# A change to a kernel

A Trainium2 kernel in Tile for eight cores. Each change is traced through the code before it is run; then its result is given, and at the end why.

## The inputs

From the reference program:

~~~python
D_MODEL = 1024
BATCH = 1
SEQ = 512
DEPTH = 1
NSA_HEADS = 16
NSA_KV_GROUPS = 4
NSA_Q_PER_GROUP = NSA_HEADS // NSA_KV_GROUPS
NSA_HEAD_DIM = 64
CMP_BLOCK = 32
CMP_STRIDE = 16
CMP_HIDDEN = 4 * NSA_HEAD_DIM
SEL_BLOCK = 64
SEL_TOPK = 8
WINDOW = 512
Q_BLOCK = 64
SSM_D_INNER = 2 * D_MODEL
SSM_HEAD_DIM = 64
SSM_HEADS = SSM_D_INNER // SSM_HEAD_DIM
SSM_GROUPS = 4
SSM_STATE = 128
SSM_CONV = 4
SSM_CHUNK = 128
FFN_HIDDEN = 2816
FFN_CONV = 3
Q_W = NSA_HEADS * NSA_HEAD_DIM
KV_W = NSA_KV_GROUPS * NSA_HEAD_DIM
NSA_GATE_W = 3 * NSA_HEADS
SSM_BC_W = SSM_GROUPS * SSM_STATE
SSM_XBC_W = SSM_D_INNER + 2 * SSM_BC_W
IN_SIZES = (Q_W, KV_W, KV_W, KV_W, KV_W, KV_W, KV_W, NSA_GATE_W, SSM_D_INNER, SSM_XBC_W, SSM_HEADS, D_MODEL, D_MODEL)
IN_W = Q_W + 6 * KV_W + NSA_GATE_W + SSM_D_INNER + SSM_XBC_W + SSM_HEADS + 2 * D_MODEL
EPS = 1e-6
NEG_INF = -1e30
kernel_name = 'hybrid_nsa_ssd_convglu_block'
~~~

The reference program's inputs, by name, type and shape, before any split over the cores:

~~~text
x: bfloat16 [1, 512, 1024]
norm1_w: bfloat16 [1, 1024]
w_in: bfloat16 [1, 1024, 9808]
nsa_q_gain: bfloat16 [1, 64]
nsa_k_gain: bfloat16 [1, 3, 64]
cmp_pe_k: bfloat16 [1, 32, 64]
cmp_pe_v: bfloat16 [1, 32, 64]
cmp_wk1: bfloat16 [1, 2048, 256]
cmp_wk2: bfloat16 [1, 256, 64]
cmp_wv1: bfloat16 [1, 2048, 256]
cmp_wv2: bfloat16 [1, 256, 64]
ssm_conv_w: bfloat16 [1, 4, 3072]
ssm_conv_b: bfloat16 [1, 3072]
ssm_dt_bias: bfloat16 [1, 32]
ssm_a_log: bfloat16 [1, 32]
ssm_d: bfloat16 [1, 32]
ssm_norm_w: bfloat16 [1, 2048]
w_proj_a: bfloat16 [1, 1024, 1024]
w_proj_b: bfloat16 [1, 2048, 1024]
w_out: bfloat16 [1, 1024, 1024]
norm2_w: bfloat16 [1, 1024]
ffn_w_up: bfloat16 [1, 1024, 5632]
ffn_conv_w: bfloat16 [1, 3, 5632]
ffn_conv_b: bfloat16 [1, 5632]
ffn_w_down: bfloat16 [1, 2816, 1024]
~~~

## The kernel

This version passes the check below. Parts that the changes do not touch are left out, as marked.

~~~python
import numpy as np
import ml_dtypes
import concourse.bass as bass
from concourse import mybir
from concourse.kernels.custom_comms.mesh import tile_mesh_allgather_device, tile_mesh_alltoall_device
BF = mybir.dt.bfloat16
F32 = mybir.dt.float32
AF = mybir.ActivationFunctionType
ALU = mybir.AluOpType
AX = mybir.AxisListType
NEG = -1e30
EPS = 1e-6
def input_shard_spec():
    return {}
def _consts():
    bf = ml_dtypes.bfloat16
    i = np.arange(128)
    ident = np.eye(128)
    m1 = np.where(i[None, :] > i[:, None], NEG, 0.0)
    tgt = (i[:, None] > i[None, :]).astype(float)
    tle = (i[:, None] <= i[None, :]).astype(float)
    ones = np.ones((128, 128))
# ... lines 23 to 50 left out
def kernel(tc, ins, outs):
# ... lines 52 to 54 left out
    sy = nc.sync
    V, A, PE, PL = nc.vector, nc.scalar, nc.tensor, nc.gpsimd
    SET_LN = "natural_log_exp_and_others"
    bigc, cm2c, kaugc, slqc, slac = _consts()
    bigd = nc.inline_tensor(bigc, name="c_big")
    cm2d = nc.inline_tensor(cm2c, name="c_cm2")
    kaugd = nc.inline_tensor(kaugc, name="c_kaug")
    slqd = nc.inline_tensor(slqc, name="c_slq")
    slad = nc.inline_tensor(slac, name="c_sla")
    w_in = ins["w_in"][0]
    def a2a(dst, src):
        tile_mesh_alltoall_device(tc, dst, src, "R p S f -> S p R f", replica_groups=G8)
    def ag(dst, src):
        tile_mesh_allgather_device(tc, dst, src, "R p f -> S p R f", replica_groups=G8)
    with ExitStack() as st:
        st.enter_context(tc.manual_schedule(engines={mybir.EngineType.Activation}))
        sb = st.enter_context(tc.tile_pool(name="sb", bufs=1, side="left"))
        e1, e2 = ExitStack(), ExitStack()
        pe1 = e1.enter_context(tc.tile_pool(name="e1", bufs=1, side="left", reuse_waits="tile"))
        pe2 = e2.enter_context(tc.tile_pool(name="e2", bufs=1, side="right", reuse_waits="tile"))
        wk = e2.enter_context(tc.tile_pool(name="wk", bufs=2, side="right", reuse_waits="tile"))
        psA = st.enter_context(tc.tile_pool(name="psA", bufs=6, space=bass.MemoryType.PSUM))
        psB = st.enter_context(tc.tile_pool(name="psB", bufs=2, space=bass.MemoryType.PSUM))
        def T(shape, dt, name):
            return sb.tile(shape, dt, name=name)
        def T1(shape, dt, name):
            return pe1.tile(shape, dt, name=name)
        def T2(shape, dt, name):
            return pe2.tile(shape, dt, name=name)
        def bank(pool=psA, tag="bk"):
            return pool.tile([128, 512], F32, name="bk", tag=tag)
        xt = T1([128, 4, 1024], BF, "xt")
        xs_ap = ins["x"][0].rearrange("(t p) d -> p t d", p=128)
        for t in range(4):
            (A if t % 2 else sy).dma_start(out=xt[:, t, :], in_=xs_ap[:, t, :])
        cb = T([128, 7 * 128], BF, "cb")
        A.dma_start(out=cb[:], in_=bigd[:, :])
        ident, m1, tgt, tle, ones, bd, cm1 = [cb[:, 128 * i:128 * i + 128] for i in range(7)]
        PM = T([128, 128], BF, "PM")
        PL.memset(PM[:], 0.0)
        R = {"n1w": 0, "kg": 8, "qg": 9, "pe": 10}
        PC = T([5, 512], BF, "PC")
        A.dma_start(out=PM[0:8, :], in_=ins["norm1_w"][0].rearrange("(k p) -> k p", p=128))
        psp = sy.partition_id()
        par = psp & 1
        grp2 = psp & 6
        def wload(name, segs, eng=sy):
            n = sum(s[1] for s in segs)
            w = T1([128, 8, n], BF, name)
            o = 0
            for off, c in segs:
                eng.dma_start(out=w[:, :, o:o + c],
                              in_=w_in[:, bass.ds(off, c)].rearrange("(k p) c -> p k c", p=128))
                o += c
            return w
        wxs = wload("wxs", [(psp * 256 + 4656, 256)])
        wB = wload("wB", [(grp2 * 64 + 6704, 128)])
        wC = wload("wC", [(grp2 * 64 + 7216, 128)])
        cwv, cbv = ins["ssm_conv_w"][0], ins["ssm_conv_b"]
        for src, r, n in ((cwv, 0, 4), (cbv, 4, 1)):
            sy.dma_start(out=PC[r:r + n, 0:256], in_=src[:, bass.ds(psp * 256, 256)])
            sy.dma_start(out=PC[r:r + n, 256:512].rearrange("r (a c) -> r a c", a=2),
                         in_=src[:, 2048:3072].rearrange("r (a c) -> r a c", a=2)[:, :, bass.ds(grp2 * 64, 128)])
        wv = wload("wv", [(grp2 * 32 + 1792, 64), (grp2 * 32 + 2304, 64), (psp * 6 + 2560, 6), (psp * 4 + 7728, 4)])
        dtb = T([128, 12], BF, "dtb")
        for i, nm in enumerate(("ssm_dt_bias", "ssm_a_log", "ssm_d")):
            sy.dma_start(out=dtb[:, 4 * i:4 * i + 4], in_=ins[nm][0:1, bass.ds(psp * 4, 4)].broadcast_to([128, 4]))
        wz = wload("wz", [(psp * 256 + 2608, 256)])
        sy.dma_start(out=PM[8:9, :], in_=ins["nsa_k_gain"][0:1, 1:3, :].rearrange("a b d -> a (b d)"))
        for h in range(2):
            sy.dma_start(out=PM[9:10, 64 * h:64 * h + 64], in_=ins["nsa_q_gain"][0:1, :])
        sy.dma_start(out=PM[10:26, :], in_=ins["cmp_pe_k"][0].rearrange("(j u) d -> j (u d)", u=2), cond=par == 0)
        sy.dma_start(out=PM[10:26, :], in_=ins["cmp_pe_v"][0].rearrange("(j u) d -> j (u d)", u=2), cond=par == 1)
        wkk = wload("wkk", [(grp2 * 32 + 1536, 64), (grp2 * 32 + 2048, 64)])
        wq = wload("wq", [(psp * 128, 128)])
        wkc = wload("wkc", [(par * 256 + grp2 * 32 + 1024, 64)])
        w1 = T1([128, 16, 256], BF, "w1")
        w2 = T1([128, 2, 64], BF, "w2")
        for cnd, a, b in ((par == 0, "cmp_wk1", "cmp_wk2"), (par == 1, "cmp_wv1", "cmp_wv2")):
            sy.dma_start(out=w1[:], in_=ins[a][0].rearrange("(j p) c -> p j c", p=128), cond=cnd)
            sy.dma_start(out=w2[:], in_=ins[b][0].rearrange("(j p) c -> p j c", p=128), cond=cnd)
        KT = [T2([96, 512], BF, "KTs"), T2([96, 512], BF, "KTw"), T2([96, 32], BF, "KTc")]
        for i, (o, n) in enumerate(((0, 512), (512, 512), (1024, 32))):
            sy.dma_start(out=KT[i][64:96, :], in_=kaugd[:, o:o + n])
        QT1 = T2([96, 2, 512], BF, "QT1")
        QT2 = T2([96, 2, 512], BF, "QT2")
        sy.dma_start(out=QT1[64:96, :, :], in_=slqd[bass.ds(psp, 1), :, :, :].rearrange("a r h q -> r (a h) q"))
        slab = T([128, 2, 32], BF, "slab")
        sy.dma_start(out=slab[:].rearrange("p a b -> p (a b)"), in_=slad[bass.ds(psp, 1), :].broadcast_to([128, 64]))
        cm2 = T([32, 512], BF, "cm2")
        sy.dma_start(out=cm2[:], in_=cm2d[:, :])
        kcg = T([32, 64], BF, "kcg")
        sy.dma_start(out=kcg[:], in_=ins["nsa_k_gain"][0:1, 0, :].broadcast_to([32, 64]))
        wg = wload("wg", [(psp * 256 + 7760, 256)])
        xo = T([64, 1024], BF, "xo")
        sy.dma_start(out=xo[:], in_=ins["x"][0, bass.ds(psp * 64, 64), :])
        PM2 = T([128, 128], BF, "PM2")
        PL.memset(PM2[:], 0.0)
        R2 = {"n2w": 0, "snw": 8, "fw": 12, "fb": 30}
        sy.dma_start(out=PM2[0:8, :], in_=ins["norm2_w"][0].rearrange("(k p) -> k p", p=128))
        sy.dma_start(out=PM2[8:10, :], in_=ins["ssm_norm_w"][0, bass.ds(psp * 256, 256)].rearrange("(i p) -> i p", p=128))
        FW = (128, 128, 96)
        for gv in range(2):
            for i in range(3):
                sy.dma_start(out=PM2[12 + 9 * gv + 3 * i:15 + 9 * gv + 3 * i, 0:FW[i]],
# ... lines 160 to 165 left out
        pdv = V.partition_id()
# ... lines 167 to 176 left out
        PMT = T([128, 128], F32, "PMT")
        PCT = T([128, 4, 8], F32, "PCT")
        hT = T1([128, 8, 512], BF, "hT")
        def tp(dst, src, n, cols=128):
            b = bank()
            bb = b[:, 0:64].bitcast(BF)[0:cols, 0:n]
            PE.transpose(bb, src, ident[0:n, 0:n])
            V.tensor_copy(dst, bb)
        def pc(name, i=0, n=1):
            return PMT[:, R[name] + i:R[name] + i + n]
        tp(PMT[:, 0:8], PM[0:8, :], 8)
        xb = [bank() for _ in range(4)]
        xv = [b[:].bitcast(BF).rearrange("p (k q) -> p k q", k=2) for b in xb]
        for t in range(4):
            for k in range(8):
                PE.transpose(xv[k // 2][:, k % 2, 128 * t:128 * t + 128], xt[:, t, 128 * k:128 * k + 128], ident)
            jk = wk.tile([128, 1024], BF, name="jk", tag="jk")
# ... lines 194 to 207 left out
        for k in range(8):
            if k % 3 == 2:
                xw = wk.tile([128, 512], F32, name="xw", tag="xw")
                A.activation(xw[:], xv[k // 2][:, k % 2, :], AF.Copy, scale=pc("n1w", k))
                PL.tensor_tensor(hT[:, k, :], xw[:], rb[:], ALU.mult)
            else:
                V.scalar_tensor_tensor(hT[:, k, :], xv[k // 2][:, k % 2, :], pc("n1w", k), rb[:], ALU.mult, ALU.mult)
        def proj(w, c0, n=128):
            b = bank()
            for k in range(8):
                PE.matmul(b[0:n, :], w[:, k, c0:c0 + n], hT[:, k, :], start=k == 0, stop=k == 7)
            return b
# ... lines 220 to 225 left out
        xT = T2([128, 4, 512], BF, "xT")
        pre = T1([128, 4, 515], BF, "pre")
        PL.memset(pre[:, :, 0:3], 0.0)
        wsrc = [(wxs, 0), (wxs, 128), (wB, 0), (wC, 0)]
        def conv(i):
            b2 = bank()
            for j in range(4):
                PE.matmul(b2[:], dgs[:, 4 * i + j, :], pre[:, i, j:j + 512], start=j == 0, stop=j == 3)
            A.activation(xT[:, i, :], b2[:], AF.Silu, bias=PCT[:, i, 4:5])
        for i in range(4):
            b = proj(*wsrc[i])
            (V.tensor_copy if i % 2 else A.copy)(pre[:, i, 3:515], b[:])
            if i:
                conv(i - 1)
        Vt = T2([128, 4, 2, 65], BF, "Vt")
        PL.memset(Vt[:, :, :, 64:65], 1.0)
        gdt = T([128, 4, 10], F32, "gdt")
        for t in range(4):
            b = bank()
            for k in range(8):
                PE.matmul(b[:, 0:138], hT[:, k, 128 * t:128 * t + 128], wv[:, k, :], start=k == 0, stop=k == 7)
            V.tensor_copy(gdt[:, t, :], b[:, 128:138])
            A.copy(Vt[:, t, :, 0:64], b[:, 0:128].rearrange("p (a d) -> p a d", a=2))
            if t == 0:
                conv(3)
        zs = T2([128, 2, 512], BF, "zs")
        for i in range(2):
            b = proj(wz, 128 * i)
            A.activation(zs[:, i, :], b[:], AF.Silu)
        A.preload_act_table_set(SET_LN)
        dtx = T([128, 4, 4], F32, "dtx")
# ... lines 257 to 278 left out
        gsg = T([128, 4, 6], F32, "gsg")
        A.activation(gsg[:], gdt[:, :, 0:6], AF.Exp, scale=-1.0)
        V.tensor_scalar(gsg[:], gsg[:], 1.0, None, ALU.add)
        V.reciprocal(gsg[:], gsg[:])
        b = bank()
        bb = b[:, 0:64].bitcast(BF)
        PE.transpose(bb, PM[:], ident)
        V.tensor_copy(PMT[:, 8:26], bb[:, 8:26])
        qgs = T([128, 1], F32, "qgs")
        V.tensor_scalar(qgs[:], pc("qg"), 0.125, None, ALU.mult)
        qk = [proj(wkk, 0), proj(wq, 0)]
        for b, gain, dsts in ((qk[0], pc("kg"), (KT[0][0:64, :], KT[1][0:64, :])),
                              (qk[1], qgs[:], (QT1[0:64, 0, :], QT1[0:64, 1, :]))):
            sq = wk.tile([128, 512], BF, name="sq", tag="sq")
# ... lines 293 to 295 left out
            ms = wk.tile([128, 512], F32, name="ms", tag="ms")
            A.activation(ms[:], b2[:], AF.Ln, scale=1.0 / 64, bias=epsb[:])
            A.activation(ms[:], ms[:], AF.Exp, scale=-0.5)
            for h in range(2):
                s = slice(64 * h, 64 * h + 64)
                V.scalar_tensor_tensor(dsts[h], b[s, :], gain[s, :], ms[s, :], ALU.mult, ALU.mult)
        for h in range(2):
            PL.tensor_copy(QT2[0:64, h, :], QT1[0:64, h, :])
        b = bank()
        for u in range(2):
            for k in range(8):
                PE.matmul(b[64 * u:64 * u + 64, 0:256], wkc[:, k, :], hT[:, k, u::2], start=k == 0, stop=k == 7)
        X2 = T1([128, 16, 32], BF, "X2")
        bv = b[:, 0:256].rearrange("p (c j) -> p j c", j=8)
        V.tensor_copy(X2[:, 0:8, 0:31], bv[:, :, 0:31])
        V.tensor_copy(X2[:, 8:16, 0:31], bv[:, :, 1:32])
        V.tensor_copy(X2[:, :, 31], pc("pe", 0, 16))
        gs = T2([128, 8, 2, 64], BF, "gs")
        for i in range(2):
            b = proj(wg, 128 * i)
            A.copy(gs[:, :, i, :], b[:].rearrange("p (s f) -> p s f", s=8))
        b = bank()
        for hb in range(2):
            for j in range(16):
                PE.matmul(b[:, 32 * hb:32 * hb + 32], w1[:, j, 128 * hb:128 * hb + 128], X2[:, j, :], start=j == 0, stop=j == 15)
        hid = T([128, 2, 32], F32, "hid")
        hie = T([128, 2, 32], F32, "hie")
        hib = T([128, 2, 32], BF, "hib")
        bv = b[:, 0:64].rearrange("p (a c) -> p a c", a=2)
        hpe = T([128, 2], F32, "hpe")
        V.tensor_copy(hpe[:], bv[:, :, 31])
        V.tensor_tensor(hid[:], bv, hpe[:].unsqueeze(2).broadcast_to([128, 2, 32]), ALU.add)
        A.activation(hie[:], hid[:], AF.Exp, scale=-1.0)
        A.activation(hie[:], hie[:], AF.Ln, bias=1.0)
        A.activation(hie[:], hie[:], AF.Exp, scale=-1.0)
        V.tensor_tensor(hib[:], hid[:], hie[:], ALU.mult)
        b = bank()
        for hb in range(2):
            PE.matmul(b[0:32, 0:64], hib[:, hb, :], w2[:, hb, :], start=hb == 0, stop=hb == 1)
        kcs = T([32, 64], BF, "kcs")
        V.tensor_copy(kcs[:], b[0:32, 0:64])
        kcr = T([32, 8, 64], BF, "kcr")
        ag(kcr[:], kcs[:])
        gr = T([128, 8, 2, 64], BF, "gr")
        a2a(gr[:].rearrange("p r a f -> p r (a f)"), gs[:].rearrange("p r a f -> p r (a f)"))
        e1.close()
        pl1 = st.enter_context(tc.tile_pool(name="l1", bufs=1, side="left", reuse_waits="tile"))
        wpb = pl1.tile([128, 16, 1024], BF, name="wpb")
        for c in range(8):
            sy.dma_start(out=wpb[:, 2 * c:2 * c + 2, :],
                         in_=ins["w_proj_b"][0, 256 * c:256 * c + 256, :].rearrange("(k p) c -> p k c", p=128))
        wpa = pl1.tile([128, 8, 1024], BF, name="wpa")
        for c in range(4):
            sy.dma_start(out=wpa[:, 2 * c:2 * c + 2, :],
                         in_=ins["w_proj_a"][0, 256 * c:256 * c + 256, :].rearrange("(k p) c -> p k c", p=128))
        wo = pl1.tile([128, 8, 1024], BF, name="wo")
        for c in range(4):
            sy.dma_start(out=wo[:, 2 * c:2 * c + 2, :],
                         in_=ins["w_out"][0, 256 * c:256 * c + 256, :].rearrange("(k p) c -> p k c", p=128))
        wu = pl1.tile([128, 8, 2, 352], BF, name="wu")
        for c in range(2):
            for gv in range(2):
                sy.dma_start(out=wu[:, 4 * c:4 * c + 4, gv, :],
                             in_=ins["ffn_w_up"][0, 512 * c:512 * c + 512, bass.ds(psp * 352 + 2816 * gv, 352)].rearrange("(k p) c -> p k c", p=128))
        wd = pl1.tile([128, 3, 1024], BF, name="wd")
        for i in range(3):
            sy.dma_start(out=wd[0:FW[i], i, :], in_=ins["ffn_w_down"][0, bass.ds(psp * 352 + 128 * i, FW[i]), :])
        PMT2 = T([128, 128], F32, "PMT2")
        b = bank()
        bb = b[:, 0:64].bitcast(BF)
        PE.transpose(bb, PM2[:], ident)
        V.tensor_copy(PMT2[:], bb)
        def pc2(name, i=0, n=1):
            return PMT2[:, R2[name] + i:R2[name] + i + n]
        b = bank()
# ... lines 371 to 391 left out
        ysb = T2([128, 2, 512], F32, "ysb")
        def ssd_state(c):
            b = bank()
            PE.matmul(b[:, 0:256], Bt[:, c, :], xdd[:, c].rearrange("p h d -> p (h d)"), start=True, stop=True)
            if c == 0:
                V.tensor_copy(prev[:, 1, :], b[:, 0:256])
            else:
                pt = wk.tile([128, 256], F32, name="pt", tag="pt")
                PL.tensor_tensor(pt[:].rearrange("p (h d) -> p h d", h=4), prev[:, c, :].rearrange("p (h d) -> p h d", h=4),
                                 ed[:, 2, c, :].unsqueeze(2).broadcast_to([128, 4, 64]), ALU.mult)
                V.tensor_tensor(prev[:, c + 1, :], pt[:], b[:, 0:256], ALU.add)
            PL.tensor_copy(prb[:, c + 1, :], prev[:, c + 1, :])
        mts = []
        def ssd_a(c):
            cs = slice(128 * c, 128 * c + 128)
            sg = wk.tile([128, 2, 4, 128], BF, name="sg", tag="sg")
            PL.tensor_tensor(sg[:, 0], tle.unsqueeze(1).broadcast_to([128, 4, 128]),
                             ah[:, 0, 4 * c:4 * c + 4].unsqueeze(2).broadcast_to([128, 4, 128]), ALU.mult)
            for h in range(4):
                V.tensor_scalar(sg[:, 1, h, :], tle, ahf[:, 1, 4 * c + h:4 * c + h + 1], None, ALU.mult)
            b2 = bank()
            PE.matmul(b2[:, 0:128], xT[:, 2, cs], xT[:, 3, cs], start=True, stop=True)
            cbm = wk.tile([128, 128], BF, name="cbm", tag="cbm")
            V.tensor_tensor(cbm[:], b2[:, 0:128], tle, ALU.mult)
            b = bank()
            for q in (1, 0):
                PE.matmul(b[:], tgt, sg[:, q].rearrange("p h l -> p (h l)"), start=q == 1, stop=q == 0)
            dc = wk.tile([128, 4, 128], BF, name="dc", tag="dc")
            A.activation(dc[:].rearrange("p h l -> p (h l)"), b[:], AF.Exp)
            mt = wk.tile([128, 4, 128], BF, name="mt", tag="mt")
            V.tensor_tensor(mt[:], dc[:], cbm[:].unsqueeze(1).broadcast_to([128, 4, 128]), ALU.mult)
            mts.append(mt)
        def ssd_b(c):
            cs = slice(128 * c, 128 * c + 128)
            mt = mts[c]
            b3 = bank()
            for h in range(4):
                PE.matmul(b3[:, 64 * h:64 * h + 64], mt[:, h, :], xd[:, c, h, :], start=True, stop=True)
            yc = wk.tile([128, 256], BF, name="yc", tag="yc")
            if c:
                PE.matmul(b3[:, 256:512], xT[:, 3, cs], prb[:, c, :], start=True, stop=True)
                yo = wk.tile([128, 256], F32, name="yo", tag="yo")
                V.tensor_tensor(yo[:].rearrange("p (h d) -> p h d", h=4), b3[:, 256:512].rearrange("p (h d) -> p h d", h=4),
                                ed[:, 0, c, :].unsqueeze(2).broadcast_to([128, 4, 64]), ALU.mult)
                V.tensor_tensor(yc[:], yo[:], b3[:, 0:256], ALU.add)
            else:
                V.tensor_copy(yc[:], b3[:, 0:256])
            b4 = bank()
            bv = b4[:, 0:128].bitcast(BF).rearrange("p (i l) -> p i l", i=2)
            for i in range(2):
                PE.transpose(bv[:, i, :], yc[:, 128 * i:128 * i + 128], ident)
            for i in range(2):
                V.scalar_tensor_tensor(ysb[:, i, cs], xT[:, i, cs], sd[:, i:i + 1], bv[:, i, :], ALU.mult, ALU.add)
        kcv = T([32, 2, 64], BF, "kcv")
        Vc = T([32, 65], BF, "Vc")
        PL.memset(Vc[:, 64:65], 1.0)
        kss = T([32, 2], F32, "kss")
        kcn = T([32, 64], BF, "kcn")
        def att_kc():
            V.tensor_copy(kcv[:], kcr[:, bass.ds(pdv & 6, 2), :])
            V.tensor_copy(Vc[:, 0:64], kcv[:, 1, :])
            V.scalar_tensor_tensor(kcn[:], kcv[:, 0, :], 1.0, kcv[:, 0, :], ALU.mult, ALU.mult, accum_out=kss[:, 0:1])
            V.tensor_scalar(kss[:, 1:2], kss[:, 0:1], 1.0 / 64, EPS, ALU.mult, ALU.add)
            PL.tensor_tensor(kss[:, 1:2], kss[:, 1:2], mh[0:32, 0:1], ALU.pow)
            V.scalar_tensor_tensor(kcn[:], kcv[:, 0, :], kss[:, 1:2], kcg[:], ALU.mult, ALU.mult)
            b = bank()
            PE.transpose(b[0:64, 0:16].bitcast(BF), kcn[:], ident[0:32, 0:32])
            V.tensor_copy(KT[2][0:64, :], b[0:64, 0:16].bitcast(BF))
        AUG = T2([128, 4, 2, 32], BF, "AUG")
        PL.tensor_copy(AUG[:], slab[:].unsqueeze(1).broadcast_to([128, 4, 2, 32]))
        PT = T2([128, 4, 4, 512], BF, "PT")
        PTc = T2([32, 2, 512], BF, "PTc")
        def att_p1c():
            b = bank()
            for h in range(2):
                for t in range(4):
                    o = b[:, 32 * (4 * h + t):32 * (4 * h + t) + 32]
                    PE.matmul(o, QT1[0:67, h, 128 * t:128 * t + 128], KT[2][0:67, :], start=True, stop=False)
                    PE.matmul(o, ident, cm1[:, 32 * t:32 * t + 32], start=False, stop=True)
            for h in range(2):
                V.tensor_reduce(AUG[:, :, h, 5], b[:, 128 * h:128 * h + 128].rearrange("p (t c) -> p t c", t=4), AX.X, ALU.max, negate=True)
        def att_p1(h, br):
            for t in range(4):
                b = bank()
                PE.matmul(b[:, 0:128 * t + 128], QT1[0:67, h, 128 * t:128 * t + 128], KT[br][0:67, 0:128 * t + 128], start=True, stop=False)
                PE.matmul(b[:, 128 * t:128 * t + 128], ident, m1, start=False, stop=True)
                V.tensor_reduce(AUG[:, t, h, 3 + br:4 + br], b[:, 0:128 * t + 128], AX.X, ALU.max, negate=True)
        def att_aug(h):
            b = bank()
            bv = b[64:96, 0:256].bitcast(BF)
            for t in range(4):
                PE.transpose(bv[:, 128 * t:128 * t + 128], AUG[:, t, h, :], ident)
            V.tensor_copy(QT2[64:96, h, :], bv)
        def att_p2(h, br):
            for kt in range(4):
                w = 512 - 128 * kt
                b = bank()
                PE.matmul(b[:, 0:w], KT[br][0:70, 128 * kt:128 * kt + 128], QT2[0:70, h, 128 * kt:512], start=True, stop=False)
                PE.matmul(b[:, 0:128], m1, ident, start=False, stop=True)
                A.activation(PT[:, 2 * h + br, kt, 128 * kt:512], b[:, 0:w], AF.Exp)
        def att_p2c(h):
            b = bank()
            PE.matmul(b[0:32, :], KT[2][0:70, :], QT2[0:70, h, :], start=True, stop=False)
            PE.matmul(b[0:32, :], ident[0:32, 0:32], cm2[:], start=False, stop=True)
            A.activation(PTc[:, h, :], b[0:32, :], AF.Exp)
        sna = T2([128, 8, 64], BF, "sna")
        vis0 = T([128, 1], F32, "vis0")
        V.tensor_scalar(vis0[:], cm1[:, 0:1], -1e29, None, ALU.is_gt)
        def att_pv(t):
            b = bank(psB, "ov")
            for h in range(2):
                o = b[:, 65 * (3 * h):65 * (3 * h) + 65]
                PE.matmul(o, PTc[:, h, 128 * t:128 * t + 128], Vc[:], start=True, stop=True)
                for br in range(2):
                    o = b[:, 65 * (3 * h + 1 + br):65 * (3 * h + 1 + br) + 65]
                    for kt in range(t + 1):
                        PE.matmul(o, PT[:, 2 * h + br, kt, 128 * t:128 * t + 128], Vt[:, kt, br, :], start=kt == 0, stop=kt == t)
            ov = b[:, 0:390].rearrange("p (i d) -> p i d", i=6)
            rc = wk.tile([128, 6], F32, name="rc", tag="rc")
            V.reciprocal(rc[:], ov[:, :, 64])
            V.tensor_tensor(rc[:], rc[:], gsg[:, t, :], ALU.mult)
            if t == 0:
                V.tensor_scalar(rc[:, 0:6:3], rc[:, 0:6:3], vis0[:], None, ALU.mult)
            tm = wk.tile([128, 6, 64], F32, name="tm", tag="tm")
            V.tensor_tensor(tm[:], ov[:, :, 0:64], rc[:].unsqueeze(2).broadcast_to([128, 6, 64]), ALU.mult)
            tv = tm[:].rearrange("p (h r) d -> p h r d", h=2)
            ya = wk.tile([128, 2, 64], BF, name="ya", tag="ya")
            y2 = wk.tile([128, 2, 64], F32, name="y2", tag="y2")
            PL.tensor_tensor(y2[:], tv[:, :, 0, :], tv[:, :, 1, :], ALU.add)
            PL.tensor_tensor(ya[:], y2[:], tv[:, :, 2, :], ALU.add)
            b = bank()
            bv = b[:, 0:64].bitcast(BF)
            PE.transpose(bv, ya[:].rearrange("p a b -> p (a b)"), ident)
            V.tensor_copy(sna[:, 2 * t:2 * t + 2, :], bv.rearrange("p (s f) -> p s f", s=2))
        ssd_state(0)
        ssd_a(0)
        ssd_state(1)
        ssd_a(1)
# ... lines 530 to 532 left out
        att_p1(0, 1)
        ssd_b(1)
        ssd_a(2)
        att_kc()
        att_p1c()
        att_aug(0)
        ssd_a(3)
        att_p2(0, 0)
        ssd_b(2)
        att_p1(1, 0)
        att_p2(0, 1)
        ssd_b(3)
        yz = T2([128, 2, 512], F32, "yz")
        yq = T2([128, 2, 512], BF, "yq")
        snb = T2([128, 8, 3, 64], BF, "snb")
        b = bank(psB, "ov")
        for i in range(2):
            PL.tensor_tensor(yz[:, i, :], ysb[:, i, :], zs[:, i, :], ALU.mult) if i else V.tensor_tensor(yz[:, i, :], ysb[:, i, :], zs[:, i, :], ALU.mult)
            A.activation(yq[:, i, :], yz[:, i, :], AF.Square)
            PE.matmul(b[:], ones, yq[:, i, :], start=i == 0, stop=i == 1)
            V.tensor_scalar(snb[:, :, 1 + i - 1, :], yz[:, i, :].rearrange("p (s f) -> p s f", s=8), pc2("snw", i), None, ALU.mult)
        A.copy(snb[:, :, 2, :], b[:].rearrange("p (s f) -> p s f", s=8))
        rcb = T([128, 8, 3, 64], BF, "rcb")
        a2a(rcb[:].rearrange("p r a f -> p r (a f)"), snb[:].rearrange("p r a f -> p r (a f)"))
        att_p1(1, 1)
        att_aug(1)
        att_p2(1, 0)
        att_p2(1, 1)
        att_p2c(0)
        att_p2c(1)
        gt = T([128, 16, 64], F32, "gt")
        gtf = gt[:].rearrange("p a f -> p (a f)")
        A.activation(gtf, gr[:].rearrange("p r a f -> p (r a f)"), AF.Exp, scale=-1.0)
        A.activation(gtf, gtf, AF.Ln, bias=1.0)
        A.activation(gtf, gtf, AF.Exp, scale=-1.0)
        for t in range(4):
            att_pv(t)
        rca = T([128, 8, 64], BF, "rca")
        a2a(rca[:], sna[:])
        e2.close()
        pf = st.enter_context(tc.tile_pool(name="pf", bufs=1, side="right", reuse_waits="tile"))
        def TF(shape, dt, name):
            return pf.tile(shape, dt, name=name)
        xTo = TF([128, 8, 64], F32, "xTo")
        b = bank()
        bv = b[:, 0:256].bitcast(BF).rearrange("p (k q) -> p k q", k=8)
        for k in range(8):
            PE.transpose(bv[:, k, :], xo[:, 128 * k:128 * k + 128], ident[0:64, 0:64])
        V.tensor_copy(xTo[:], bv)
        fdg = TF([128, 18, 128], BF, "fdg")
        for i in range(18):
            V.tensor_scalar(fdg[:, i, :], ident, pc2("fw", i), None, ALU.mult)
        sq4 = TF([128, 4, 64], F32, "sq4")
        rv = rcb[:, :, 2, :].rearrange("p (g u) f -> p g u f", u=2)
        V.tensor_tensor(sq4[:], rv[:, :, 0, :], rv[:, :, 1, :], ALU.add)
        A.activation(sq4[:], sq4[:], AF.Ln, scale=1.0 / 512, bias=epsb[:])
        A.activation(sq4[:], sq4[:], AF.Exp, scale=-0.5)
        yn = TF([128, 8, 2, 64], BF, "yn")
        for u in range(2):
            V.tensor_tensor(yn[:].rearrange("p (g u) i f -> p g u i f", u=2)[:, :, u],
                            rcb[:].rearrange("p (g u) i f -> p g u i f", u=2)[:, :, u, 0:2, :],
                            sq4[:].unsqueeze(2).broadcast_to([128, 4, 2, 64]), ALU.mult)
        bb_ = bank()
        for j in range(8):
            for k in range(16):
                PE.matmul(bb_[:, 64 * j:64 * j + 64], wpb[:, k, 128 * j:128 * j + 128], yn[:, k // 2, k % 2, :], start=k == 0, stop=k == 15)
        ma = TF([128, 512], F32, "ma")
        mb = TF([128, 512], F32, "mb")
        mg = TF([128, 8, 64], BF, "mg")
        V.tensor_tensor(mb[:], bb_[:], gt[:, 8:16, :].rearrange("p a f -> p (a f)"), ALU.mult)
        ba = bank()
        for j in range(8):
            for k in range(8):
                PE.matmul(ba[:, 64 * j:64 * j + 64], wpa[:, k, 128 * j:128 * j + 128], rca[:, k, :], start=k == 0, stop=k == 7)
        V.tensor_tensor(ma[:], ba[:], gt[:, 0:8, :].rearrange("p a f -> p (a f)"), ALU.mult)
        V.tensor_tensor(mg[:].rearrange("p a f -> p (a f)"), ma[:], mb[:], ALU.add)
        b = bank()
        for j in range(8):
            for k in range(8):
                PE.matmul(b[:, 64 * j:64 * j + 64], wo[:, k, 128 * j:128 * j + 128], mg[:, k, :], start=k == 0, stop=k == 7)
        x2 = TF([128, 8, 64], F32, "x2")
        x2f = x2[:].rearrange("p a f -> p (a f)")
        V.tensor_tensor(x2f, b[:], xTo[:].rearrange("p a f -> p (a f)"), ALU.add)
        x2q = TF([128, 8, 64], BF, "x2q")
        A.activation(x2q[:].rearrange("p a f -> p (a f)"), x2f, AF.Square)
# ... lines 618 to 687 left out
~~~

## The check

Each version is built for the chip and then run in the instruction-level simulator with its race detector on. The run must end, and the outputs must be finite and agree with the reference within bounds. A version can fail by a data race, a semaphore race, a deadlock, NaN or inf, wrong values, a read of memory that it has not written, or a refusal by the build. The simulator fills memory that was never written with NaN and refuses most reads of bytes that still belong to an earlier tile. Tile gives a tile its slot at its first write; tiles of one tag take their slots in the order in which the code first writes them, while other ready work may be reordered; a deadlock over slots is found when the kernel is built. The race detector takes semaphore waits and drains, with what follows from them, as order. Queue order serves between TensorE's matmuls and transposes, except in the row-tile case below; on another engine it does not order a compute instruction's write after an earlier compute instruction's read, whatever the distance. It also counts as data races, when nothing orders them, two engines on one PSUM bank and 32-partition quadrant, reads included; two matmuls from different row tiles of one tiling mode into one bank and quadrant; and two Pool instructions in which different Q7 cores both read or both write the same 16 partitions, the cores being counted from each operand's start partition. A wait on an engine's compute instruction covers its earlier compute instructions. Most reads of SBUF or PSUM bytes last written under another tensor's name are refused, padding included.

## Change 1, to the kernel above

~~~diff
--- before.py
+++ after.py
@@ -62,6 +62,14 @@
     slqd = nc.inline_tensor(slqc, name="c_slq")
     slad = nc.inline_tensor(slac, name="c_sla")
     w_in = ins["w_in"][0]
+    gates = {}
+    def gated(key, out, in_):
+        d = sy.dma_start(out=out, in_=in_)
+        gates.setdefault(key, []).append(d)
+    def open_gate(key, inst):
+        for d in gates[key]:
+            tc.add_manual_dep(d.ins, inst.ins.name, mybir.DependencyInfo(mybir.DependencyClass.Sync, mybir.DependencyReason.DATA))
+    g_kc, g_b, g_a = "kc", "b", "a"
     def a2a(dst, src):
         tile_mesh_alltoall_device(tc, dst, src, "R p S f -> S p R f", replica_groups=G8)
     def ag(dst, src):
@@ -85,16 +93,16 @@
             return pool.tile([128, 512], F32, name="bk", tag=tag)
         xt = T1([128, 4, 1024], BF, "xt")
         xs_ap = ins["x"][0].rearrange("(t p) d -> p t d", p=128)
+        cb = T([128, 7 * 128], BF, "cb")
+        A.dma_start(out=cb[:, 0:128], in_=bigd[:, 0:128])
         for t in range(4):
-            (A if t % 2 else sy).dma_start(out=xt[:, t, :], in_=xs_ap[:, t, :])
-        cb = T([128, 7 * 128], BF, "cb")
-        A.dma_start(out=cb[:], in_=bigd[:, :])
+            (sy if t % 2 else A).dma_start(out=xt[:, t, :], in_=xs_ap[:, t, :])
         ident, m1, tgt, tle, ones, bd, cm1 = [cb[:, 128 * i:128 * i + 128] for i in range(7)]
         PM = T([128, 128], BF, "PM")
         PL.memset(PM[:], 0.0)
         R = {"n1w": 0, "kg": 8, "qg": 9, "pe": 10}
         PC = T([5, 512], BF, "PC")
-        A.dma_start(out=PM[0:8, :], in_=ins["norm1_w"][0].rearrange("(k p) -> k p", p=128))
+        sy.dma_start(out=PM[0:8, :], in_=ins["norm1_w"][0].rearrange("(k p) -> k p", p=128))
         psp = sy.partition_id()
         par = psp & 1
         grp2 = psp & 6
@@ -108,31 +116,33 @@
                 o += c
             return w
         wxs = wload("wxs", [(psp * 256 + 4656, 256)])
-        wB = wload("wB", [(grp2 * 64 + 6704, 128)])
-        wC = wload("wC", [(grp2 * 64 + 7216, 128)])
+        A.dma_start(out=cb[:, 128:896], in_=bigd[:, 128:896])
+        wkc = wload("wkc", [(par * 256 + grp2 * 32 + 1024, 64)])
         cwv, cbv = ins["ssm_conv_w"][0], ins["ssm_conv_b"]
         for src, r, n in ((cwv, 0, 4), (cbv, 4, 1)):
             sy.dma_start(out=PC[r:r + n, 0:256], in_=src[:, bass.ds(psp * 256, 256)])
             sy.dma_start(out=PC[r:r + n, 256:512].rearrange("r (a c) -> r a c", a=2),
                          in_=src[:, 2048:3072].rearrange("r (a c) -> r a c", a=2)[:, :, bass.ds(grp2 * 64, 128)])
-        wv = wload("wv", [(grp2 * 32 + 1792, 64), (grp2 * 32 + 2304, 64), (psp * 6 + 2560, 6), (psp * 4 + 7728, 4)])
-        dtb = T([128, 12], BF, "dtb")
-        for i, nm in enumerate(("ssm_dt_bias", "ssm_a_log", "ssm_d")):
-            sy.dma_start(out=dtb[:, 4 * i:4 * i + 4], in_=ins[nm][0:1, bass.ds(psp * 4, 4)].broadcast_to([128, 4]))
-        wz = wload("wz", [(psp * 256 + 2608, 256)])
-        sy.dma_start(out=PM[8:9, :], in_=ins["nsa_k_gain"][0:1, 1:3, :].rearrange("a b d -> a (b d)"))
-        for h in range(2):
-            sy.dma_start(out=PM[9:10, 64 * h:64 * h + 64], in_=ins["nsa_q_gain"][0:1, :])
-        sy.dma_start(out=PM[10:26, :], in_=ins["cmp_pe_k"][0].rearrange("(j u) d -> j (u d)", u=2), cond=par == 0)
-        sy.dma_start(out=PM[10:26, :], in_=ins["cmp_pe_v"][0].rearrange("(j u) d -> j (u d)", u=2), cond=par == 1)
-        wkk = wload("wkk", [(grp2 * 32 + 1536, 64), (grp2 * 32 + 2048, 64)])
-        wq = wload("wq", [(psp * 128, 128)])
-        wkc = wload("wkc", [(par * 256 + grp2 * 32 + 1024, 64)])
         w1 = T1([128, 16, 256], BF, "w1")
         w2 = T1([128, 2, 64], BF, "w2")
         for cnd, a, b in ((par == 0, "cmp_wk1", "cmp_wk2"), (par == 1, "cmp_wv1", "cmp_wv2")):
             sy.dma_start(out=w1[:], in_=ins[a][0].rearrange("(j p) c -> p j c", p=128), cond=cnd)
             sy.dma_start(out=w2[:], in_=ins[b][0].rearrange("(j p) c -> p j c", p=128), cond=cnd)
+        sy.dma_start(out=PM[10:26, :], in_=ins["cmp_pe_k"][0].rearrange("(j u) d -> j (u d)", u=2), cond=par == 0)
+        sy.dma_start(out=PM[10:26, :], in_=ins["cmp_pe_v"][0].rearrange("(j u) d -> j (u d)", u=2), cond=par == 1)
+        wB = wload("wB", [(grp2 * 64 + 6704, 128)])
+        wC = wload("wC", [(grp2 * 64 + 7216, 128)])
+        wg = wload("wg", [(psp * 256 + 7760, 256)])
+        wv = wload("wv", [(grp2 * 32 + 1792, 64), (grp2 * 32 + 2304, 64), (psp * 6 + 2560, 6), (psp * 4 + 7728, 4)])
+        dtb = T([128, 12], BF, "dtb")
+        for i, nm in enumerate(("ssm_dt_bias", "ssm_a_log", "ssm_d")):
+            sy.dma_start(out=dtb[:, 4 * i:4 * i + 4], in_=ins[nm][0:1, bass.ds(psp * 4, 4)].broadcast_to([128, 4]))
+        sy.dma_start(out=PM[8:9, :], in_=ins["nsa_k_gain"][0:1, 1:3, :].rearrange("a b d -> a (b d)"))
+        for h in range(2):
+            sy.dma_start(out=PM[9:10, 64 * h:64 * h + 64], in_=ins["nsa_q_gain"][0:1, :])
+        wkk = wload("wkk", [(grp2 * 32 + 1536, 64), (grp2 * 32 + 2048, 64)])
+        wq = wload("wq", [(psp * 128, 128)])
+        wz = wload("wz", [(psp * 256 + 2608, 256)])
         KT = [T2([96, 512], BF, "KTs"), T2([96, 512], BF, "KTw"), T2([96, 32], BF, "KTc")]
         for i, (o, n) in enumerate(((0, 512), (512, 512), (1024, 32))):
             sy.dma_start(out=KT[i][64:96, :], in_=kaugd[:, o:o + n])
@@ -145,7 +155,6 @@
         sy.dma_start(out=cm2[:], in_=cm2d[:, :])
         kcg = T([32, 64], BF, "kcg")
         sy.dma_start(out=kcg[:], in_=ins["nsa_k_gain"][0:1, 0, :].broadcast_to([32, 64]))
-        wg = wload("wg", [(psp * 256 + 7760, 256)])
         xo = T([64, 1024], BF, "xo")
         sy.dma_start(out=xo[:], in_=ins["x"][0, bass.ds(psp * 64, 64), :])
         PM2 = T([128, 128], BF, "PM2")
@@ -232,11 +241,56 @@
             for j in range(4):
                 PE.matmul(b2[:], dgs[:, 4 * i + j, :], pre[:, i, j:j + 512], start=j == 0, stop=j == 3)
             A.activation(xT[:, i, :], b2[:], AF.Silu, bias=PCT[:, i, 4:5])
+        X2 = T1([128, 16, 32], BF, "X2")
+        kcr = T([32, 8, 64], BF, "kcr")
+        def compress_in():
+            b = bank()
+            for u in range(2):
+                for k in range(8):
+                    PE.matmul(b[64 * u:64 * u + 64, 0:256], wkc[:, k, :], hT[:, k, u::2], start=k == 0, stop=k == 7)
+            bv = b[:, 0:256].rearrange("p (c j) -> p j c", j=8)
+            V.tensor_copy(X2[:, 0:8, 0:31], bv[:, :, 0:31])
+            V.tensor_copy(X2[:, 8:16, 0:31], bv[:, :, 1:32])
+        def compress_mlp():
+            b = bank()
+            bb = b[:, 0:64].bitcast(BF)
+            PE.transpose(bb, PM[:], ident)
+            V.tensor_copy(PMT[:, 8:26], bb[:, 8:26])
+            V.tensor_copy(X2[:, :, 31], pc("pe", 0, 16))
+            b = bank()
+            for hb in range(2):
+                for j in range(16):
+                    PE.matmul(b[:, 32 * hb:32 * hb + 32], w1[:, j, 128 * hb:128 * hb + 128], X2[:, j, :], start=j == 0, stop=j == 15)
+            hid = T([128, 2, 32], F32, "hid")
+            hie = T([128, 2, 32], F32, "hie")
+            hib = T([128, 2, 32], BF, "hib")
+            bv = b[:, 0:64].rearrange("p (a c) -> p a c", a=2)
+            hpe = T([128, 2], F32, "hpe")
+            V.tensor_copy(hpe[:], bv[:, :, 31])
+            V.tensor_tensor(hid[:], bv, hpe[:].unsqueeze(2).broadcast_to([128, 2, 32]), ALU.add)
+            A.activation(hib[:], hid[:], AF.Silu)
+            b = bank()
+            for hb in range(2):
+                PE.matmul(b[0:32, 0:64], hib[:, hb, :], w2[:, hb, :], start=hb == 0, stop=hb == 1)
+            kcs = T([32, 64], BF, "kcs")
+            V.tensor_copy(kcs[:], b[0:32, 0:64])
+            ag(kcr[:], kcs[:])
         for i in range(4):
             b = proj(*wsrc[i])
             (V.tensor_copy if i % 2 else A.copy)(pre[:, i, 3:515], b[:])
             if i:
                 conv(i - 1)
+            if i == 1:
+                compress_in()
+            if i == 3:
+                conv(3)
+                compress_mlp()
+        gs = T2([128, 8, 2, 64], BF, "gs")
+        for i in range(2):
+            b = proj(wg, 128 * i)
+            A.copy(gs[:, :, i, :], b[:].rearrange("p (s f) -> p s f", s=8))
+        gr = T([128, 8, 2, 64], BF, "gr")
+        a2a(gr[:].rearrange("p r a f -> p r (a f)"), gs[:].rearrange("p r a f -> p r (a f)"))
         Vt = T2([128, 4, 2, 65], BF, "Vt")
         PL.memset(Vt[:, :, :, 64:65], 1.0)
         gdt = T([128, 4, 10], F32, "gdt")
@@ -246,8 +300,6 @@
                 PE.matmul(b[:, 0:138], hT[:, k, 128 * t:128 * t + 128], wv[:, k, :], start=k == 0, stop=k == 7)
             V.tensor_copy(gdt[:, t, :], b[:, 128:138])
             A.copy(Vt[:, t, :, 0:64], b[:, 0:128].rearrange("p (a d) -> p a d", a=2))
-            if t == 0:
-                conv(3)
         zs = T2([128, 2, 512], BF, "zs")
         for i in range(2):
             b = proj(wz, 128 * i)
@@ -280,10 +332,6 @@
         A.activation(gsg[:], gdt[:, :, 0:6], AF.Exp, scale=-1.0)
         V.tensor_scalar(gsg[:], gsg[:], 1.0, None, ALU.add)
         V.reciprocal(gsg[:], gsg[:])
-        b = bank()
-        bb = b[:, 0:64].bitcast(BF)
-        PE.transpose(bb, PM[:], ident)
-        V.tensor_copy(PMT[:, 8:26], bb[:, 8:26])
         qgs = T([128, 1], F32, "qgs")
         V.tensor_scalar(qgs[:], pc("qg"), 0.125, None, ALU.mult)
         qk = [proj(wkk, 0), proj(wq, 0)]
@@ -301,65 +349,28 @@
                 V.scalar_tensor_tensor(dsts[h], b[s, :], gain[s, :], ms[s, :], ALU.mult, ALU.mult)
         for h in range(2):
             PL.tensor_copy(QT2[0:64, h, :], QT1[0:64, h, :])
-        b = bank()
-        for u in range(2):
-            for k in range(8):
-                PE.matmul(b[64 * u:64 * u + 64, 0:256], wkc[:, k, :], hT[:, k, u::2], start=k == 0, stop=k == 7)
-        X2 = T1([128, 16, 32], BF, "X2")
-        bv = b[:, 0:256].rearrange("p (c j) -> p j c", j=8)
-        V.tensor_copy(X2[:, 0:8, 0:31], bv[:, :, 0:31])
-        V.tensor_copy(X2[:, 8:16, 0:31], bv[:, :, 1:32])
-        V.tensor_copy(X2[:, :, 31], pc("pe", 0, 16))
-        gs = T2([128, 8, 2, 64], BF, "gs")
-        for i in range(2):
-            b = proj(wg, 128 * i)
-            A.copy(gs[:, :, i, :], b[:].rearrange("p (s f) -> p s f", s=8))
-        b = bank()
-        for hb in range(2):
-            for j in range(16):
-                PE.matmul(b[:, 32 * hb:32 * hb + 32], w1[:, j, 128 * hb:128 * hb + 128], X2[:, j, :], start=j == 0, stop=j == 15)
-        hid = T([128, 2, 32], F32, "hid")
-        hie = T([128, 2, 32], F32, "hie")
-        hib = T([128, 2, 32], BF, "hib")
-        bv = b[:, 0:64].rearrange("p (a c) -> p a c", a=2)
-        hpe = T([128, 2], F32, "hpe")
-        V.tensor_copy(hpe[:], bv[:, :, 31])
-        V.tensor_tensor(hid[:], bv, hpe[:].unsqueeze(2).broadcast_to([128, 2, 32]), ALU.add)
-        A.activation(hie[:], hid[:], AF.Exp, scale=-1.0)
-        A.activation(hie[:], hie[:], AF.Ln, bias=1.0)
-        A.activation(hie[:], hie[:], AF.Exp, scale=-1.0)
-        V.tensor_tensor(hib[:], hid[:], hie[:], ALU.mult)
-        b = bank()
-        for hb in range(2):
-            PE.matmul(b[0:32, 0:64], hib[:, hb, :], w2[:, hb, :], start=hb == 0, stop=hb == 1)
-        kcs = T([32, 64], BF, "kcs")
-        V.tensor_copy(kcs[:], b[0:32, 0:64])
-        kcr = T([32, 8, 64], BF, "kcr")
-        ag(kcr[:], kcs[:])
-        gr = T([128, 8, 2, 64], BF, "gr")
-        a2a(gr[:].rearrange("p r a f -> p r (a f)"), gs[:].rearrange("p r a f -> p r (a f)"))
+        wpb = T([128, 16, 1024], BF, "wpb")
+        for c in range(8):
+            gated(g_kc, out=wpb[:, 2 * c:2 * c + 2, :],
+                         in_=ins["w_proj_b"][0, 256 * c:256 * c + 256, :].rearrange("(k p) c -> p k c", p=128))
+        wpa = T([128, 8, 1024], BF, "wpa")
+        for c in range(4):
+            gated(g_kc, out=wpa[:, 2 * c:2 * c + 2, :],
+                         in_=ins["w_proj_a"][0, 256 * c:256 * c + 256, :].rearrange("(k p) c -> p k c", p=128))
         e1.close()
         pl1 = st.enter_context(tc.tile_pool(name="l1", bufs=1, side="left", reuse_waits="tile"))
-        wpb = pl1.tile([128, 16, 1024], BF, name="wpb")
-        for c in range(8):
-            sy.dma_start(out=wpb[:, 2 * c:2 * c + 2, :],
-                         in_=ins["w_proj_b"][0, 256 * c:256 * c + 256, :].rearrange("(k p) c -> p k c", p=128))
-        wpa = pl1.tile([128, 8, 1024], BF, name="wpa")
-        for c in range(4):
-            sy.dma_start(out=wpa[:, 2 * c:2 * c + 2, :],
-                         in_=ins["w_proj_a"][0, 256 * c:256 * c + 256, :].rearrange("(k p) c -> p k c", p=128))
         wo = pl1.tile([128, 8, 1024], BF, name="wo")
         for c in range(4):
-            sy.dma_start(out=wo[:, 2 * c:2 * c + 2, :],
+            gated(g_b, out=wo[:, 2 * c:2 * c + 2, :],
                          in_=ins["w_out"][0, 256 * c:256 * c + 256, :].rearrange("(k p) c -> p k c", p=128))
         wu = pl1.tile([128, 8, 2, 352], BF, name="wu")
         for c in range(2):
             for gv in range(2):
-                sy.dma_start(out=wu[:, 4 * c:4 * c + 4, gv, :],
+                gated(g_a, out=wu[:, 4 * c:4 * c + 4, gv, :],
                              in_=ins["ffn_w_up"][0, 512 * c:512 * c + 512, bass.ds(psp * 352 + 2816 * gv, 352)].rearrange("(k p) c -> p k c", p=128))
         wd = pl1.tile([128, 3, 1024], BF, name="wd")
         for i in range(3):
-            sy.dma_start(out=wd[0:FW[i], i, :], in_=ins["ffn_w_down"][0, bass.ds(psp * 352 + 128 * i, FW[i]), :])
+            gated(g_a, out=wd[0:FW[i], i, :], in_=ins["ffn_w_down"][0, bass.ds(psp * 352 + 128 * i, FW[i]), :])
         PMT2 = T([128, 128], F32, "PMT2")
         b = bank()
         bb = b[:, 0:64].bitcast(BF)
@@ -448,7 +459,7 @@
         kss = T([32, 2], F32, "kss")
         kcn = T([32, 64], BF, "kcn")
         def att_kc():
-            V.tensor_copy(kcv[:], kcr[:, bass.ds(pdv & 6, 2), :])
+            open_gate(g_kc, V.tensor_copy(kcv[:], kcr[:, bass.ds(pdv & 6, 2), :]))
             V.tensor_copy(Vc[:, 0:64], kcv[:, 1, :])
             V.scalar_tensor_tensor(kcn[:], kcv[:, 0, :], 1.0, kcv[:, 0, :], ALU.mult, ALU.mult, accum_out=kss[:, 0:1])
             V.tensor_scalar(kss[:, 1:2], kss[:, 0:1], 1.0 / 64, EPS, ALU.mult, ALU.add)
@@ -457,9 +468,10 @@
             b = bank()
             PE.transpose(b[0:64, 0:16].bitcast(BF), kcn[:], ident[0:32, 0:32])
             V.tensor_copy(KT[2][0:64, :], b[0:64, 0:16].bitcast(BF))
+        KO = (0, 512, 896, 1152)
         AUG = T2([128, 4, 2, 32], BF, "AUG")
         PL.tensor_copy(AUG[:], slab[:].unsqueeze(1).broadcast_to([128, 4, 2, 32]))
-        PT = T2([128, 4, 4, 512], BF, "PT")
+        PT = T2([128, 4, 1280], BF, "PT")
         PTc = T2([32, 2, 512], BF, "PTc")
         def att_p1c():
             b = bank()
@@ -488,7 +500,7 @@
                 b = bank()
                 PE.matmul(b[:, 0:w], KT[br][0:70, 128 * kt:128 * kt + 128], QT2[0:70, h, 128 * kt:512], start=True, stop=False)
                 PE.matmul(b[:, 0:128], m1, ident, start=False, stop=True)
-                A.activation(PT[:, 2 * h + br, kt, 128 * kt:512], b[:, 0:w], AF.Exp)
+                A.activation(PT[:, 2 * h + br, KO[kt]:KO[kt] + w], b[:, 0:w], AF.Exp)
         def att_p2c(h):
             b = bank()
             PE.matmul(b[0:32, :], KT[2][0:70, :], QT2[0:70, h, :], start=True, stop=False)
@@ -505,7 +517,7 @@
                 for br in range(2):
                     o = b[:, 65 * (3 * h + 1 + br):65 * (3 * h + 1 + br) + 65]
                     for kt in range(t + 1):
-                        PE.matmul(o, PT[:, 2 * h + br, kt, 128 * t:128 * t + 128], Vt[:, kt, br, :], start=kt == 0, stop=kt == t)
+                        PE.matmul(o, PT[:, 2 * h + br, KO[kt] + 128 * (t - kt):KO[kt] + 128 * (t - kt) + 128], Vt[:, kt, br, :], start=kt == 0, stop=kt == t)
             ov = b[:, 0:390].rearrange("p (i d) -> p i d", i=6)
             rc = wk.tile([128, 6], F32, name="rc", tag="rc")
             V.reciprocal(rc[:], ov[:, :, 64])
@@ -523,6 +535,7 @@
             bv = b[:, 0:64].bitcast(BF)
             PE.transpose(bv, ya[:].rearrange("p a b -> p (a b)"), ident)
             V.tensor_copy(sna[:, 2 * t:2 * t + 2, :], bv.rearrange("p (s f) -> p s f", s=2))
+        att_kc()
         ssd_state(0)
         ssd_a(0)
         ssd_state(1)
@@ -533,7 +546,6 @@
         att_p1(0, 1)
         ssd_b(1)
         ssd_a(2)
-        att_kc()
         att_p1c()
         att_aug(0)
         ssd_a(3)
@@ -568,6 +580,7 @@
         for t in range(4):
             att_pv(t)
         rca = T([128, 8, 64], BF, "rca")
+        rcg = T([128, 1], BF, "rcg")
         a2a(rca[:], sna[:])
         e2.close()
         pf = st.enter_context(tc.tile_pool(name="pf", bufs=1, side="right", reuse_waits="tile"))
@@ -584,7 +597,7 @@
             V.tensor_scalar(fdg[:, i, :], ident, pc2("fw", i), None, ALU.mult)
         sq4 = TF([128, 4, 64], F32, "sq4")
         rv = rcb[:, :, 2, :].rearrange("p (g u) f -> p g u f", u=2)
-        V.tensor_tensor(sq4[:], rv[:, :, 0, :], rv[:, :, 1, :], ALU.add)
+        open_gate(g_b, V.tensor_tensor(sq4[:], rv[:, :, 0, :], rv[:, :, 1, :], ALU.add))
         A.activation(sq4[:], sq4[:], AF.Ln, scale=1.0 / 512, bias=epsb[:])
         A.activation(sq4[:], sq4[:], AF.Exp, scale=-0.5)
         yn = TF([128, 8, 2, 64], BF, "yn")
@@ -604,6 +617,7 @@
         for j in range(8):
             for k in range(8):
                 PE.matmul(ba[:, 64 * j:64 * j + 64], wpa[:, k, 128 * j:128 * j + 128], rca[:, k, :], start=k == 0, stop=k == 7)
+        open_gate(g_a, PL.tensor_copy(rcg[:], rca[:, 0, 0:1]))
         V.tensor_tensor(ma[:], ba[:], gt[:, 0:8, :].rearrange("p a f -> p (a f)"), ALU.mult)
         V.tensor_tensor(mg[:].rearrange("p a f -> p (a f)"), ma[:], mb[:], ALU.add)
         b = bank()
~~~

### Trace

1. The hunks, in diff order.
   - New helpers `gated` and `open_gate`, and the keys "kc", "b" and "a".
   - The `cb` load is split into columns 0:128 and 128:896. The `xt` loads swap queues, and the `PM[0:8]` load moves to `sy`.
   - Weight loads are reordered (`wkc`, `w1`, `w2`, `wB`, `wC`, `wg`, `wv`, `wz`).
   - `compress_in` and `compress_mlp` replace the later compression block. `hib` comes from one Silu, and `ag(kcr)` and `a2a(gr)` run earlier.
   - `conv(3)` moves into the loop. The `PM` transpose moves into `compress_mlp`.
   - `wpb` and `wpa` move from `pl1` to `sb`. The DMAs of `wpb`, `wpa`, `wo`, `wu` and `wd` are gated.
   - `PT` becomes `[128, 4, 1280]`, indexed through `KO`.
   - `att_kc()` runs first, `rcg` is added, and three gates are opened.

2. Early loads. `cb[:, 0:128]` holds `ident`, and `tp(PMT[:, 0:8], ...)` needs only that. `m1` to `cm1` lie in 128:896, filled by `A.dma_start(out=cb[:, 128:896], ...)`, traced before any printed compute. The halves join exactly: 128 + 768 = 896. `xt` slices 0 and 2 come by A, 1 and 3 by `sy`, so all four are written. `PL.memset(PM[:], 0.0)` still precedes every `PM` load, and Tile tracks the write-after-write.

3. Does the early `PE.transpose(bb, PM[:], ident)` read rows not yet loaded? Rows 0:8, 8:9, 9:10 and 10:26 are all loaded in code that precedes the call, and the memset fills 26:128. Exactly one of the two `cond` loads applies, by parity. The copy writes `PMT[:, 8:26]`, which covers kg, qg and pe. The later `qgs` and `pc("kg")` find their data there.

4. `compress_in` at i = 1. `wkc` and `hT` are written by then. u = 0 writes partitions 0:64 and u = 1 writes 64:128 of one bank, from full 128-row contractions. These are different column tiles of one row group, so no row-tile conflict arises. Columns 0:31 of X2 are filled for j 0..7 from c 0..30, and for j 8..15 from c 1..31. Column 31 is written in `compress_mlp`. Every element of `X2` is therefore written before the `w1` matmuls.

5. `compress_mlp` at i = 3. `conv(2)`, `conv(3)`, then the MLP. `pre[:, 3]` is complete because `V.tensor_copy` for i = 3 precedes it. The two accumulation groups for hb = 0 and 1 share a bank but run one after the other, in columns 0:32 and 32:64. The second `start` clears bits, not data, as the Trainium skill's PSUM page states; the first group is finished by then. Silu(hid) equals hid times the sigmoid that the removed three activations built. It lies before `A.preload_act_table_set(SET_LN)`, among other Silu calls, and A is scheduled in code order. `hie` has no write and no reader left, so no stale read can arise.

6. Banks. Every new `bank()` is drained within its function by V or A. For i = 3, `proj` is copied by V before the banks of `conv(2)`, `conv(3)` and the MLP are needed. No holder waits on A work placed after its own user. Six slots suffice.

7. Do the gates form a cycle? Each edge makes a load wait for a compute instruction traced later.
   - "kc": 8 + 4 loads of `wpb` and `wpa` wait for the `kcv` copy, which needs `ag(kcr)`. Nothing on that path reads `wpb` or `wpa`.
   - "b": 4 loads of `wo` wait for the `sq4` add, which needs `rcb`. `wo` is first read after `mg`.
   - "a": 4 + 3 loads of `wu` and `wd` wait for the `rcg` copy, which needs only `rca`. No printed line before it reads `wu` or `wd`.

   Could a gated load at the head of `sy` block a DMA that its own gate needs? Only Activation is under `manual_schedule`. The `sy` stream is put in an order that respects dependencies, so a load not yet ready is not placed ahead of what it waits for. The collective helper's body is not printed. Its inputs `kcs`, `gs`, `snb` and `sna` depend on no gated load, so the graph is acyclic.

8. Slots. `wo`, `wu` and `wd` reuse `e1` space after its tiles are released. No `e1` reader waits on a gate. `wpb` and `wpa` have own names in `sb`, so they overlay nothing. `pf` waits for `e2`, whose last use, `a2a(rca[:], sna[:])`, needs no gated load.

9. `PT` packing. Widths 512, 384, 256 and 128 start at 0, 512, 896 and 1152, ending at 1280. At t = 0, kt = 0 the read is 0:128. At t = 2, kt = 1 it is 640:768, inside 512:896. At t = 3, kt = 3 it is 1152:1280. Each read holds query tile t of key tile kt, as before, and `att_p2` wrote it.

10. `att_kc` moved first. `kcr`, `pdv`, `kcg` and `KT[2][64:96]` are ready from earlier code. `mh` is defined in lines left out. `rca` is written by `a2a` before `PL.tensor_copy(rcg[:], rca[:, 0, 0:1])`. Both operands are SBUF, `[128, 1]`, start partition 0, so each core keeps to its partitions; legal for Pool.

11. Space. `wpb` and `wpa` add 49,152 bytes to `sb` while `e1` is live; `PT` gives back 6,144.
    - `sb`: printed tiles near 18.4 KiB plus 48, so 66.4.
    - `e1`: printed tiles 53,688 bytes, 52.4 KiB, with `dgs` about 4 more.
    - `e2`: 44,640 bytes, 43.6 KiB.
    - `wk`: about 16,416 × 2 bytes, 32.1 KiB.

    That is about 198.5 KiB against the roughly 208 KiB that the Trainium skill's SBUF page gives. `Bt`, `xd`, `xdd`, `prev`, `prb` and `rb` are declared in lines left out, with pools and shapes unseen, and could consume the rest. The total cannot be formed. After `e1.close()` the left side is about 33 KiB of `pl1`, below `e1`. The tightness stays an open risk, not a shown overflow.

12. Weighing. No race, missing write or cycle follows from the printed lines. The riskiest new access is the early transpose of `PM`, closed by its loads all being moved ahead of the loop; next is the gated `sy` stream, closed by the acyclic order of step 7. The remaining doubt is a build refusal for space. The forecast is that the version passes.

Verdict before the run: it passes the check (chance of passing: 64 in 100).

### Result

The version was refused by the build.

~~~text
ValueError: Not enough space for pool "wk" with 32.0625 kb per partition, max_allocated=0 in MemoryType.SB. There was 24.84375 kb per partition left
Pool allocated at kernel.py:97
~~~

## Trying a fix

The build refuses pool "wk": it asks for 32.0625 KiB per partition and finds 24.84375, so 7.21875 are missing. The request recounts exactly: the printed `wk` tags sum to 16,416 bytes, times two bufs. It did not grow. What grew is `sb`: `wpb = T([128, 16, 1024], BF, "wpb")` and `wpa = T([128, 8, 1024], BF, "wpa")` add 32 + 16 KiB that stand beside `e1`, `e2` and `wk`; `PT` returns only 6. Step 11 left this open; the tiles in left-out lines likely supply the difference. A repair must take at least 7.21875 KiB off what is reserved while `e1` lives. Moving `wpa` back to `pl1` gives 16 and keeps its gate, and the larger `wpb` keeps its early place. Moving `wpb` would give up more than needed.

~~~diff
--- before.py
+++ after.py
@@ -354,10 +354,10 @@
             gated(g_kc, out=wpb[:, 2 * c:2 * c + 2, :],
                          in_=ins["w_proj_b"][0, 256 * c:256 * c + 256, :].rearrange("(k p) c -> p k c", p=128))
-        wpa = T([128, 8, 1024], BF, "wpa")
+        e1.close()
+        pl1 = st.enter_context(tc.tile_pool(name="l1", bufs=1, side="left", reuse_waits="tile"))
+        wpa = pl1.tile([128, 8, 1024], BF, name="wpa")
         for c in range(4):
             gated(g_kc, out=wpa[:, 2 * c:2 * c + 2, :],
                          in_=ins["w_proj_a"][0, 256 * c:256 * c + 256, :].rearrange("(k p) c -> p k c", p=128))
-        e1.close()
-        pl1 = st.enter_context(tc.tile_pool(name="l1", bufs=1, side="left", reuse_waits="tile"))
         wo = pl1.tile([128, 8, 1024], BF, name="wo")
         for c in range(4):
~~~

The room for `wk` becomes 24.84375 + 16 = 40.84375 KiB against 32.0625, which leaves 8.78125. `pl1` grows from 33 to 49 KiB, below the 52.4 of `e1`'s printed tiles, so the left side does not grow after the close. `wpa` now also waits for readers of `e1` tiles, none of which needs a gated load, so no cycle is added. The doubt left is a fault in the gates or early collectives that the space error hid. Chance of passing: 68 in 100.

The patched version passed the check.

The run confirms that 16 KiB of relief is enough and that the gates and early collectives, about which the forecast had doubts, pass; the patched version was not run on a chip. The patch cures the fault for the check. It gives up the separate space of `wpa`, which now also waits for `e1` tiles; its gate and the early `wpb` stay. The share given to left-out tiles was marked as likely.

## Why change 1 failed

The deciding rule comes from the build's message: pools open at the same time must fit together in a partition. In the passing kernel both weights lay in `pl1`, opened after `e1.close()`. That pool took over the space of `e1` and, at 81 KiB against 52.4 of `e1`'s printed tiles, may have run past it, but the weights did not count beside `e1`. The net growth of about 42 KiB broke that; without it about 66.9 KiB would have been left.

On a chip. The build refuses this version, so no program exists and nothing reaches a chip.

The trace in hindsight. Step 11 failed. It wrote "The total cannot be formed" and left space as "an open risk, not a shown overflow". Its sums were also off: printed `sb` tiles come to 20,724 bytes before the weights, not about 18.4 KiB, and printed `e2` tiles to 42,576, not 44,640. With the weights at 49,152, `e1` at 53,688 and `wk` at 32,832 the printed total is 198,972 bytes, about 13.7 KiB under 208 KiB.

Uses in the printed code suggest the sizes of the hidden tiles, though not their pools. `dgs[:, 4 * i + j, :]` implies 4 KiB in bf16. `prev[:, c + 1, :]`, 256 wide, is likely 4 KiB in F32. `prb`, `xd` and `xdd` are likely about 2 KiB each and `Bt` about 0.75 KiB. If they lie in the pools open together, those roughly 15 KiB already exceed the room, before `rb` and others. The message agrees: the printed tiles of `sb`, `e1` and `e2`, 166,140 bytes, would leave about 45.8 of 208 KiB for `wk`, well above what was left.

Step 7's conclusion stands: the patched version keeps every gate and ends. Two remarks were wrong without effect. Step 2 puts the load of `cb[:, 128:896]` before any printed compute, but `PL.memset(PM[:], 0.0)` is traced earlier. Step 12 says that the loads of `PM` were moved ahead of the loop, but they already stood ahead of it in the passing kernel.

To carry over. When a change moves large tiles from a pool opened after another closes into one that lives throughout, add up all pools open at once in bytes, and size tiles declared out of sight from how printed lines index them.
